# A change to a kernel

A Trainium2 kernel in raw Bass. Each change is traced through the code before it is run; then its result is given, and at the end why.

## The inputs

From the reference program:

~~~python
D_MODEL = 2048
BATCH = 1
SEQ = 256
DEPTH = 1
CTX_LEN = 256
GRID_W = 64
MIX_W = D_MODEL
HEAD_SIZE = 128
ATTN_W = MIX_W // 2
N_HEADS = ATTN_W // HEAD_SIZE
QK_NOPE = 128
QK_ROPE = 64
V_DIM = HEAD_SIZE
Q_RANK = D_MODEL // 4
KV_RANK = D_MODEL // 8
CONV_W = MIX_W - ATTN_W
CONV_GROUPS = CONV_W // HEAD_SIZE
N_GROUPS = MIX_W // HEAD_SIZE
FFN_DIM = ((8 * D_MODEL // 3 + 127) // 128) * 128
IN_COLS = Q_RANK + KV_RANK + QK_ROPE + 3 * CONV_W
ROPE_BASE = 10000.0
Q_BLOCK = 128
EPS = 1e-6
HEAD_DIM = 128
N_HEADS_MOBA = D_MODEL // (2 * HEAD_DIM)
N_HEADS_FOX = D_MODEL // (2 * HEAD_DIM)
MOBA_WIDTH = N_HEADS_MOBA * HEAD_DIM
FOX_WIDTH = N_HEADS_FOX * HEAD_DIM
MOBA_BLOCK = 256
MOBA_TOPK = 3
MOBA_Q_CHUNK = 64
FOX_Q_BLOCK = 128
D_FF = 4 * D_MODEL
RMS_EPS = 1e-6
IN_WIDTHS = (MOBA_WIDTH, MOBA_WIDTH, MOBA_WIDTH,
             FOX_WIDTH, FOX_WIDTH, FOX_WIDTH,
             N_HEADS_FOX,
             D_MODEL, D_MODEL)
D_IN = sum(IN_WIDTHS)
def setup_inputs(seed=0):
    out = dict(first_inputs(seed))
    for name, value in second_inputs(seed + 1).items():
        if name != "x":
            out[name + "_2"] = value
    return out
def setup_inputs(seed=0):
    import zlib
    import numpy as np
    out = dict(_drawn_inputs(seed))
    spreads = {}
    factors = {'g_mix_norm': 3.826,
     'g_q_a': 8.0,
     'g_kv_a': 4.476,
     'conv_b': 8.0,
     'g_mix_out': 4.066,
     'g_ffn_norm': 3.989,
     'ffn_conv_b': 8.0,
     'norm_mix_g_2': 5.412,
     'norm_mlp_g_2': 3.272,
     'norm_final_g_2': 2.77}
    for name, (base, spread) in spreads.items():
        noise = np.random.default_rng([zlib.crc32(name.encode()), seed]).standard_normal(out[name].shape)
        drawn = base * np.exp(spread * noise) if base else spread * noise
        out[name] = __import__('jax').numpy.asarray(drawn.astype(out[name].dtype))
    for name, factor in factors.items():
        out[name] = (out[name] * factor).astype(out[name].dtype)
    return out
~~~

## The kernel

This version passes the check below. Parts that the changes do not touch are left out, as marked.

~~~python
from contextlib import ExitStack, contextmanager
import numpy as np
import concourse.bass as bass
from concourse import mybir
P = 128
D = 2048
T = 256
KT = D // P
TB = T // P
GW = 512
KC = 2
CW = KC * GW
GC = KT // KC
NRAW = 8
NSPLIT = 4
NACC = 3
HEADS = 8
QR, KVR, ROPE = 512, 256, 64
FFN = 5504
FT = FFN // P
FF2 = 8192
HT = 16
EPS = 1e-6
MLA_SCALE = float((128 + 64) ** -0.5)
HEAD_SCALE = float(128 ** -0.5)
FAR = 1.0e30
ROOT_SCALE = 8192.0
ROOT_GUESS = float(0x5F3759DF - (1 << 30))
F32 = mybir.dt.float32
F32R = mybir.dt.float32r
I32 = mybir.dt.int32
ACT = mybir.ActivationFunctionType
ALU = mybir.AluOpType
AX = mybir.AxisListType.X
VEC_GROUPS = [
    [("c", 16), ("c_ctx", 16), ("b_ada", 96)],
    [("g_mix_norm", 16), ("g_q_a", 4), ("g_kv_a", 2), ("conv_w", 24), ("conv_b", 8), ("g_mix_out", 16),
# ... lines 38 to 74 left out
class Ledger:
# ... lines 76 to 78 left out
    def at(self, what, extra=0):
        base = self.n.get(what, 0) + extra
        return base + self.reg * self.per[what] if self.reg is not None and self.per.get(what) else base
# ... lines 82 to 94 left out
    def loop(self, trips):
# ... lines 96 to 102 left out
        assert self.name != "pe" or (self.n.get("mod_summed", 0) - start.get("mod_summed", 0)) % NACC == 0
# ... lines 104 to 114 left out
        per = self.per.get("hi_ready", 0) if self.reg is not None else 0
        return self.reg * per + self.end if per else self.end
    def raw_slot(self):
        return self.n.get("drained", 0) % NRAW
    def split_slot(self):
        return self.n.get("hi_ready", 0) % NSPLIT
    def loads(self):
        c = self.n.get("drained", 0)
        per = self.per.get("drained", 0) * 16 // NRAW if self.reg is not None else 0
        value = 16 * (c // NRAW + 1)
        return self.reg * per + value if per else value
STD = (CW,) * GC
KVG = (KC * (KVR + ROPE),) * GC
QBG = (KC * 384,) * 2
KVB = (CW,)
TAIL = (KC * 384,) * GC
WIDE = (CW,) * 6
# ... lines 132 to 138 stand in the diff
FILLS = [("x", tb, q) for tb in range(2) for q in range(4)] + ["roots"] + \
    [("ctx", tb, q) for tb in range(2) for q in range(4)] + ["vec a", "vec b"]
# ... lines 141 to 148 stand in the diff
PRJ = (CW,) * 4
CONV_COLS = [at + GW * i for i in range(2) for at in (1856, 2880, 832)]
F_AT, GA_AT, GB_AT = 6144, 6152, 8200
def program(nc, ins, consts, out, known, traced):
    with ExitStack() as ctx:
        def sb(name, shape, dt=F32, scope=ctx):
            return scope.enter_context(nc.sbuf_tensor(name, shape, dt))
        raw_in = [ctx.enter_context(nc.semaphore(f"raw_in{i}")) for i in range(NRAW)]
        def sem(name):
            return ctx.enter_context(nc.semaphore(name))
        s_hi_ready = sem("hi_ready")
        s_drained = sem("drained")
        s_chunk_used = sem("chunk_used")
        s_half_read = sem("half_read")
        s_const_in = sem("const_in")
        s_vec_in = sem("vec_in")
        s_x_in = sem("x_in")
# ... lines 166 to 181 left out
        s_turned = sem("turned")
        s_summed = sem("summed")
# ... lines 184 to 196 left out
        s_mod_summed = sem("mod_summed")
# ... lines 198 to 207 left out
        s_pt_turned = sem("pt_turned")
        s_pt_copied = sem("pt_copied")
        s_heads = sem("heads")
# ... lines 211 to 236 left out
        acc = sb("acc", [P, NACC, GW])
# ... lines 238 to 297 left out
        after = sb("after_sb", [P, TB, T], scope=sc2)
# ... lines 299 to 349 left out
        def _(sp):
# ... lines 351 to 364 left out
            def load_mod(chunks):
                for _ in range(chunks):
                    n = L.n.get("mod_chunks", 0)
                    load(W["w_ada"], KC * (n % GC), KC, (8 + n // GC) * GW, GW)
# ... lines 369 to 386 left out
            for g in range(8):
                for k in range(0, KT, KC):
                    load(W["w_ada"], k, KC, g * GW, GW)
                    if g > 0:
                        next(extra, None)
            for c, count in enumerate(KVG_SUMS):
                load(W["w_in"], KC * c, KC, QR, KVR + ROPE)
                load_mod(count)
            with_sum("w_in", 0, (1,) * GC)
# ... lines 396 to 398 left out
            for n, at in enumerate(CONV_COLS):
                with_sum("w_in", at, CONV_SUMS[n])
# ... lines 401 to 404 left out
            for g in range(4):
                for c, count in enumerate(WIDE_SUMS):
# ... lines 407 to 433 left out
            for s in range(4):
                for part in range(3):
                    group("w_in_2", (s // 2) * 3072 + part * 1024 + (s % 2) * GW)
# ... lines 437 to 522 left out
        def _(act):
# ... lines 524 to 545 left out
            def ahead(group, between=None, later=None, sums=0, side=None, third=None, split=split):
                L.end = L.n.get("hi_ready", 0)
                chunks = group
                for n, elems in enumerate(chunks):
                    if third and n == third[0]:
                        third[1]()
                    if side and n in side:
                        next(side[n], None)
                    if n == 4 and between:
                        between()
                    if n == 6 and later:
                        later()
                    split(elems)
                    L.add("drained", per(sums, n))
                if len(chunks) <= 4 and between:
                    between()
                if len(chunks) <= 4 and side and 4 in side:
                    next(side[4], None)
                if len(chunks) <= 6 and later:
                    later()
            def half():
                return halves[L.n.get("half_read", 0) % 2]
            def turn(k=1):
                L.add("half_read", k)
            def plain():
                turn()
            def squares(src, width=4 * T, after=None):
                act.wait_ge(s_half_read, L.at("half_read"))
                for j in range(src.shape[1] // width):
# ... lines 575 to 577 left out
                    if n >= 2:
                        act.wait_ge(s_summed, L.of("summed", ("sq", n - 2)))
# ... lines 580 to 582 left out
            def root(n, dst, d):
                act.wait_ge(s_summed, L.of("summed", ("sq", L.n["squared_x"] - 1)))
# ... lines 585 to 627 left out
            def x_tile(f):
                _, tb, q = FILLS[f]
                act.wait_ge(s_turned, L.of("turned", ("fill", f)))
# ... lines 631 to 640 left out
            for g in range(8):
                ahead(STD, turn if g > 0 else None, side={c: replies[GC * g + c] for c in range(GC) if GC * g + c in replies})
# ... lines 643 to 660 left out
            ahead(KVG, lambda: (turn(), next(both_norms)), None, KVG_SUMS, side={n: both_norms for n in (5, 6, 7)})
# ... lines 662 to 675 left out
            def conv_in(n):
                turn()
                if n % 3 == 1:
                    act.wait_ge(s_padded, L.of("padded", n))
                    for b in range(4):
                        i = 4 * (n // 3) + b
                        A(convt[:, b, :], zpad[:, b, 1:T + 1], ACT.Identity,
                          scale=col("conv_w", 8 + i), bias=col("conv_b", i)).then_inc(s_tapped, 1)
                        L.mark("tapped", ("c", n, b))
                if n % 3 == 2:
                    act.wait_ge(s_half_read, L.of("half_read", ("conv", n)))
                    A(squares1, convt[:], ACT.Square).then_inc(s_squared, 1)
                    L.mark("squared", ("conv", n // 3))
            def root_of(dst, src, d, summed, key):
                act.wait_ge(s_summed, L.of("summed", summed))
# ... lines 691 to 698 left out
            def conv_sums(n):
                act.wait_ge(s_summed, L.of("summed", ("conv", n)))
                A(conv_root[:, n, :], sum_bank[:, 0:8], ACT.Copy).then_inc(s_sums_read, 1)
                L.mark("sums_read", n)
                yield
            def conv_normed(n, part):
                for k in range(8 + 4 * n + 2 * part, 10 + 4 * n + 2 * part):
                    act.wait_ge(s_normed, L.of("normed", ("conv", n, part)))
                    A(mix[:, k, 0:T], convt[:, k % 4, :], ACT.Copy, scale=col("g_mix_out", k)).then_inc(s_rounded, 1)
                    L.mark("rounded", ("mix", k))
                yield
            def first_attention():
                for j in range(2 * HEADS + 3):
                    if 2 <= j <= 2 * HEADS + 1:
                        u = j - 2
                        act.wait_ge(s_heads, L.of("heads", ("mla", u)))
                        A(o1[:, u % 2, :], head_bank[:, 0:P], ACT.Square, scale=float(P ** -0.5) * ROOT_SCALE, accum_out=stat[:, 24 + u:25 + u]).then_inc(s_squared, 1)
                        L.mark("squared", ("head", u))
                    if 1 <= j <= 2 * HEADS:
                        u = j - 1
                        act.wait_ge(s_pt_turned, L.of("pt_turned", ("mla", u)))
# ... lines 720 to 731 left out
                    if j >= 3 and j % 2 == 0:
                        h = (j - 4) // 2
                        act.wait_ge(s_turned, L.of("turned", ("head", 2 * h + 1)))
                        A(mix[:, h, 0:T], head_bank[:, P:3 * P], ACT.Copy, scale=col("g_mix_out", h)).then_inc(s_rounded, 1)
                        L.mark("rounded", ("mix", h))
                    yield
            def softmax(tag, h, qb, dst):
                act.wait_ge(s_maxed, L.of("maxed", (tag, h, qb)))
                i = 2 * (h % 2) + qb
                A(dst, dst, ACT.Exp, bias=stat[:, i:i + 1], accum_out=stat[:, 8 + i:9 + i]).then_inc(s_expd, 1)
                L.mark("expd", (tag, h, qb))
            att1 = first_attention()
            ahead(STD, kv_in, None, 1)
            ahead(STD, q_in, None, 1, side={2: kv_root()})
            ahead(QBG, lambda: conv_in(0), split=split_pair)
            ahead(KVB, turn, side={0: q_root()})
            ahead(STD, lambda: turn(2), None, CONV_SUMS[1])
            ahead(QBG, lambda: conv_in(1), split=split_pair)
            ahead(KVB, turn)
            ahead(STD, lambda: turn(2), None, CONV_SUMS[2], side={6: att1})
            ahead(STD, lambda: conv_in(2), None, CONV_SUMS[3], side={1: att1, 4: att1, 6: att1})
# ... lines 753 to 765 stand in the diff
                    act.wait_ge(s_folded, L.of("folded", n - 2))
                else:
                    act.wait_ge(s_summed, L.of("summed", ("sq", n - 2)))
                if gain_of is None:
                    A(sq[:, n % 2, :], flat(xt)[:, g * 4 * T:(g + 1) * 4 * T], ACT.Square).then_inc(s_squared, 1)
                else:
                    for b in range(4):
                        ins_ = A(conv_y[n % 2][:, b, :], xt[:, 4 * g + b, :], ACT.Square, scale=gain_of(4 * g + b))
                    ins_.then_inc(s_squared, 1)
                L.mark("squared", n)
                L.add("squared_x")
            def into_ffn(g):
                turn()
                act.wait_ge(s_half_read, L.at("half_read"))
                square_x(g)
            def ffn_root():
                root_of(rstd[:, 0:T], sum_bank[:, 0:T], D, ("sq", L.n["squared_x"] - 1), "ffn")
# ... lines 783 to 838 left out
            def attend(tag, s):
                dst, heads = heads2[s // 2], range(4 * (s % 2), 4 * (s % 2) + 4)
                for j in range(6):
                    if j >= 2:
                        g = heads[j - 2]
                        act.wait_ge(s_heads, L.of("heads", (tag, g)))
                        A(dst[:, g, 0:T], head_bank[:, 0:T], ACT.Copy).then_inc(s_rounded, 1)
                        L.mark("rounded", (tag, g))
                    if 0 < j < 5:
                        g = heads[j - 1]
                        act.wait_ge(s_pt_turned, L.of("pt_turned", (tag, g)))
                        A(pt2[:, g % 2, :], turn_bank[:, 0:3 * P], ACT.Copy).then_inc(s_pt_copied, 1)
                        L.mark("pt_copied", (tag, g))
                    if j < 4:
                        h = heads[j]
# ... lines 854 to 907 left out
            for f in range(5):
# ... lines 909 to 911 left out
                elif f < 4:
# ... lines 913 to 919 left out
            def rows(g):
                for tb in range(TB):
                    act.wait_ge(s_turned, L.of("turned", ("out", g)))
# ... lines 923 to 939 left out
        def _(dve):
# ... lines 941 to 957 left out
            def sum_chunks(count):
                for _ in range(count):
                    dve.wait_ge(raw_in[L.raw_slot()], L.loads())
                    g, j = divmod(L.n.get("mod_chunks", 0), GC)
                    a = acc[:, g % NACC, :]
                    if j == 0 and g >= NACC:
                        dve.wait_ge(s_mod_summed, g - NACC + 1)
# ... lines 965 to 975 left out
                    L.mark("drained", ("mod", g) if j == GC - 1 else None)
# ... lines 977 to 979 left out
            def ahead(group, between=None, later=None, sums=0, side=None, third=None, split=split):
                L.end = L.n.get("hi_ready", 0)
                chunks = group
                for n, elems in enumerate(chunks):
                    if third and n == third[0]:
                        third[1]()
                    if side and n in side:
                        next(side[n], None)
                    if n == 4 and between:
                        between()
                    if n == 6 and later:
                        later()
                    split(elems)
                    sum_chunks(per(sums, n))
                if len(chunks) <= 4 and between:
                    between()
                if len(chunks) <= 4 and side and 4 in side:
                    next(side[4], None)
                if len(chunks) <= 6 and later:
                    later()
# ... lines 1000 to 1034 left out
            def fold_squares(k):
                for _ in range(k):
                    n = L.n.get("squared_x", 0)
                    dve.wait_ge(s_squared, L.of("squared", n))
                    if n - 2 in FOLDED:
                        dve.wait_ge(s_summed, L.of("summed", ("sq", n - 2)))
# ... lines 1041 to 1044 left out
            dve.wait_ge(s_turned, L.of("turned", "vec"))
# ... lines 1046 to 1051 left out
            def fill_taken(f):
                dve.wait_ge(s_turned, L.of("turned", ("fill", f)))
# ... lines 1054 to 1056 left out
                elif kind == "vec a":
                    n1 = VEC_ROWS[1]
                    ins_ = V.tensor_copy(vec[:, 1:3, 0:n1], bank_.rearrange("p (g n) -> p g n", n=P)[:, 0:2, 0:n1])
                elif kind == "vec b":
# ... lines 1061 to 1090 left out
            for g in range(8):
                ahead(STD, mod_rows if g > 0 else None, (lambda: mod_cols(4 * g - 4)) if g > 0 else None,
                      side={c: replies[GC * g + c] for c in range(GC) if GC * g + c in replies})
# ... lines 1094 to 1124 left out
            ahead(KVG, lambda: next(both_norms), None, KVG_SUMS, side={n: both_norms for n in (5, 6, 7)})
# ... lines 1126 to 1149 left out
            def kv_tokens():
                dve.wait_ge(s_turned, L.of("turned", "kv tokens"))
# ... lines 1152 to 1167 left out
            def mod(nth=1, b0=0):
                j = 4 * L.n.get("mod_summed", 0)
                L.add("mod_summed")
                dve.wait_ge(s_mod_summed, L.at("mod_summed"))
# ... lines 1172 to 1187 left out
            def conv_in(n):
                i = 4 * (n // 3)
                if n % 3 == 0:
                    taken(conv_y[0])
                    return
                dve.wait_ge(s_chunk_used, L.ended())
                if n % 3 == 1:
                    dve.wait_ge(s_half_read, L.at("half_read"))
                    tt(squares1, folded(half()), conv_y[0], ALU.mult).then_inc(s_half_read, 1)
                    L.mark("half_read")
                    dve.wait_ge(s_half_read, L.at("half_read"))
                    V.memset(stat[:, 63:64], 0.0).then_inc(s_padded, 1)
                    L.mark("padded", n)
                    for b in range(4):
                        dve.wait_ge(s_tapped, L.of("tapped", ("c", n, b)))
                        L.add("tapped")
                        V.scalar_tensor_tensor(convt[:, b, :], zpad[:, b, 0:T], col("conv_w", i + b),
                                               convt[:, b, :], ALU.mult, ALU.add).then_inc(s_dve_step, 1)
                        L.mark("dve_step")
                    dve.wait_ge(s_dve_step, L.at("dve_step"))
                    for b in range(4):
                        V.scalar_tensor_tensor(convt[:, b, :], zpad[:, b, 2:T + 2], col("conv_w", 16 + i + b),
                                               convt[:, b, :], ALU.mult, ALU.add).then_inc(s_dve_step, 1)
                        L.mark("dve_step")
                else:
                    dve.wait_ge(s_dve_step, L.at("dve_step"))
                    tt(convt[:], folded(half()), convt[:], ALU.mult).then_inc(s_half_read, 1)
                    L.mark("half_read", ("conv", n))
            def conv_normed(n, part):
                t = convt[:, 2 * part:2 * part + 2, :]
                dve.wait_ge(s_half_read, L.at("half_read"))
                dve.wait_ge(s_summed, L.of("summed", ("conv roots", n, part)))
                into_rows(tt(t, t, sum_bank.rearrange("p (a t) -> p a t", a=2), ALU.mult), ("conv", n, part))
                dve.wait_ge(s_normed, L.at("normed"))
                for k in range(8 + 4 * n + 2 * part, 10 + 4 * n + 2 * part):
                    dve.wait_ge(s_rounded, L.of("rounded", ("mix", k)))
                    V.scalar_tensor_tensor(mix[:, k, T:2 * T], convt[:, k % 4, :], col("g_mix_out", k),
                                           mix[:, k, 0:T].bitcast(F32), ALU.mult, ALU.subtract).then_inc(s_act_lo, 1)
                    L.mark("act_lo", ("mix", k))
                yield
# ... lines 1228 to 1237 left out
            def keys(p):
                dve.wait_ge(s_projected, L.of("projected", ("k1", p)))
                tt(ktt[:, p % 2].rearrange("p h (s t) -> p h s t", s=2), folded(half()).rearrange("p (h s) t -> p h s t", h=2),
                   rstd[:].rearrange("p (h s t) -> p h s t", h=1, s=2).to_broadcast([P, 2, 2, T]), ALU.mult).then_inc(s_half_read, 1)
                L.mark("half_read", ("k1", p))
# ... lines 1243 to 1247 left out
            def rotate(p):
                dve.wait_ge(s_rope_in, 32)
                dve.wait_ge(s_twin_in, 16)
                dve.wait_ge(s_projected, L.of("projected", ("rope", p)))
                bank_ = sum_bank if p < 3 else score_bank
                turns = [(qall[:, p % 2, 2, :], bank_[:, 0:T])]
                if p == 0:
                    turns.append((krope[:, 0:T], bank_[:, T:2 * T]))
                for x, swapped in turns:
                    tt(x, x, rope[:, 0, :], ALU.mult).then_inc(s_dve_step, 1)
                    L.mark("dve_step")
                    step(tt(swapped, swapped, rope[:, 1, :], ALU.mult))
                    ins_ = tt(x, x, swapped)
                    ins_.then_inc(s_stored_x, 1)
                    L.mark("stored_x", ("rope", p) if x is turns[-1][0] else None)
                yield
# ... lines 1264 to 1286 left out
            def onto_x(t, gate_of=None):
                if gate_of is mix_gate:
                    dve.wait_ge(s_mod_read, L.at("mod_read"))
                dve.wait_ge(s_chunk_used, L.ended())
                src = folded(half())
                if gate_of is None:
                    x4 = xt[:, bass.ds(t, 4), :]
                    ins_ = tt(x4, src, x4)
                else:
                    for b in range(4):
                        xb = xt[:, bass.ds(t + b, 1), :].rearrange("p a t -> p (a t)")
                        ins_ = V.scalar_tensor_tensor(xb, src[:, b, :], gate_of(t + b), xb, ALU.mult, ALU.add)
                ins_.then_inc(s_half_read, 1)
                L.mark("half_read")
            def mix_gate(t):
                return mod_f[:, bass.ds(t, 1)]
            def ffn_gate(t):
                return mod_f[:, bass.ds(t + 48, 1)]
            att1 = first_attention()
            ahead(STD, kv, None, 1, third=(3, kv_taken))
            ahead(STD, q_in, mod, 1, side={2: kv_root(), 7: kv_tokens()})
            ahead(QBG, lambda: conv_in(0), split=split_pair)
            ahead(KVB, lambda: queries(0), side={0: q_root()})
            ahead(STD, lambda: first_values(0), mod, CONV_SUMS[1], side={5: rotate(0)}, third=(1, lambda: keys(0)))
            ahead(QBG, lambda: conv_in(1), split=split_pair)
            ahead(KVB, lambda: queries(1))
            ahead(STD, lambda: first_values(1), mod, CONV_SUMS[2], side={5: rotate(1), 6: att1}, third=(1, lambda: keys(1)))
            ahead(STD, lambda: conv_in(2), mod, CONV_SUMS[3], side={1: att1, 4: att1, 6: att1})
            ahead(QBG, lambda: conv_in(3), split=split_pair, side={1: att1})
            ahead(KVB, lambda: queries(2))
            def both(*parts):
                for part in parts:
# ... lines 1319 to 1335 stand in the diff
                L.add("squared_x")
            def ffn_norm():
                mod()
                into_ffn(3)
                dve.wait_ge(s_mod_read, L.at("mod_read"))
                step(V.scalar_tensor_tensor(gain[:, :, 2], mod_f[:, 32:48], 1.0, cols("g_ffn_norm", 0, 16), ALU.add, ALU.mult))
                dve.wait_ge(s_half_read, L.at("half_read"))
                dve.wait_ge(s_root, L.of("root", "ffn"))
                step(V.reciprocal(rstd[:, 0:T], rstd[:, 0:T]))
                norm("hf", KT, xt, lambda k: gain[:, k, 2:3], hf, lambda k: mod_f[:, 16 + k:17 + k])
            ahead(LAST, lambda: onto_x(12, mix_gate))
            ahead(LAST, lambda: (into_ffn(0), mod()))
            for g in range(1, 3):
                ahead(LAST, lambda: into_ffn(g))
            ahead(STD, ffn_norm, None, UP_SUMS[0])
            def up(side, tile, nb=4):
                dve.wait_ge(s_chunk_used, L.ended())
                V.tensor_copy(zpad[:, 0:nb, 1:T + 1], folded(half())[:, 0:nb, :]).then_inc(s_half_read, 1)
# ... lines 1354 to 1370 left out
            for t in range(0, 2 * HT, 4):
# ... lines 1372 to 1374 left out
                ahead(STD, lambda: up(1, t),
                      lambda: (gated(t // HT, t % HT, 4, key), mod() if t + 4 in UP_MODS else None), 0 if last else UP_SUMS[t // 2 + 2])
            with L.loop(2) as i:
                for g in range(2):
                    ahead(STD, lambda: onto_x(i * 8 + 4 * g, ffn_gate))
# ... lines 1380 to 1384 left out
            for g in range(4):
                ahead(STD if g < 3 else DN11, lambda: onto_x(4 * g, ffn_gate))
# ... lines 1387 to 1402 left out
            def into_second(g):
                onto_x(4 * g, ffn_gate)
# ... lines 1405 to 1408 left out
            def roots():
                dve.wait_ge(s_summed, L.of("summed", ("sq", L.n["squared_x"] - 1)))
# ... lines 1411 to 1422 left out
            def token_roots():
                dve.wait_ge(s_turned, L.of("turned", "rtok"))
# ... lines 1425 to 1430 left out
            def attend(tag, s):
                dst, heads = heads2[s // 2], range(4 * (s % 2), 4 * (s % 2) + 4)
                for j in range(6):
                    if j < 4:
                        h = heads[j]
# ... lines 1436 to 1448 left out
                    if j >= 2:
                        g = heads[j - 2]
# ... lines 1451 to 1466 left out
            def gates():
                dve.wait_ge(s_turned, L.of("turned", "logits"))
# ... lines 1469 to 1519 left out
            def into_mlp(g):
                onto_x(4 * g)
# ... lines 1522 to 1524 left out
            def root_squared():
                dve.wait_ge(s_summed, L.of("summed", ("sq", L.n["squared_x"] - 1)))
# ... lines 1527 to 1541 left out
            for f in range(5):
# ... lines 1543 to 1546 left out
                elif f < 4:
# ... lines 1548 to 1579 left out
        def _(pe):
            L = Stream(pe, "pe", known, traced)
            mm = nc.tensor.matmul
            def half(ahead_=0):
                return halves[(L.n.get("half_read", 0) + ahead_) % 2]
            def mods_read():
                if L.mod_open:
                    pe.wait_ge(s_mod_read, L.at("mod_summed"))
                L.mod_open = False
            def free(turns=1):
                if L.n.get("half_read", 0) + turns > 2:
                    pe.wait_ge(s_half_read, L.at("half_read", turns - 2))
                mods_read()
            def mod(nth, b0=0):
                slot = L.n.get("mod_summed", 0) % NACC
                pe.wait_ge(s_drained, L.of("drained", ("mod", L.n.get("mod_summed", 0))))
                for b in range(4):
                    ins_ = mm(half(nth)[:, b0, b:b + 1], acc[:, slot, b * P:(b + 1) * P], ones[:, 0:1], start=True, stop=True)
# ... lines 1598 to 1603 stand in the diff
                L.add("drained")
                pe.wait_ge(s_drained, L.at("drained"))
                s = L.split_slot()
                return [w[:, s, :] for w in (whi, wlo)]
            def tiles(nk, width, ready=None, sums=0):
                for k0 in range(0, nk, KC):
                    if ready:
                        pe.wait_ge(s_act_lo, L.of("act_lo", ready(min(k0 + KC, nk) - 1)))
                    hi, lo = chunk(width)
                    L.add("drained", sums if isinstance(sums, int) else sums[k0 // KC])
                    n = min(KC, nk - k0)
                    for k in range(n):
                        at = slice(k * width, (k + 1) * width)
                        yield k0 + k, hi[:, at], lo[:, at], k == n - 1
            def block(o, b, hi, lo, x, k, nk):
                mm(o, hi, x[:, 0:T], start=(k == 0 and b % 2 == 0), stop=False, skip_group_check=True)
                mm(o, hi, x[:, T:2 * T], start=False, stop=False, skip_group_check=True)
                return mm(o, lo, x[:, 0:T], start=False, stop=(k == nk - 1), skip_group_check=True)
            def product(operands, nk=KT, width=GW, blocks=(0, P, 2 * P, 3 * P), ready=None, with_mod=False, sums=0,
                        side=None, done=None):
                free(len(operands))
                for k, hi, lo, last in tiles(nk, width, ready, sums):
                    if with_mod and k == KT // 2:
                        pe.wait_ge(s_half_read, L.at("half_read"))
                        mod(1)
# ... lines 1629 to 1631 left out
                    if last:
# ... lines 1633 to 1635 left out
                        for hook in side.get(k // KC, ()) if side else ():
                            next(hook)
# ... lines 1638 to 1658 left out
            def sums(chunks=4, width=T, n=None):
                free()
                per = 4 * T // width
                for c in range(chunks):
# ... lines 1663 to 1667 left out
                    ins_.then_inc(s_summed, 1)
                    L.mark("summed", ("sq", j))
# ... lines 1670 to 1673 left out
            nc.tensor.transpose(half()[:, 0, 0:P], vrows[:, 0, :], ident[:]).then_inc(s_turned, 1)
            L.mark("turned", "vec")
            turn()
            pe.wait_ge(s_filled, L.of("filled", "ones"))
            def fill(f):
# ... lines 1679 to 1681 left out
                elif f >= 12:
# ... lines 1683 to 1687 left out
                elif kind in ("vec a", "vec b"):
# ... lines 1689 to 1702 left out
                ins_.then_inc(s_turned, 1)
                L.mark("turned", ("fill", f))
# ... lines 1705 to 1715 left out
            def rows(g):
# ... lines 1717 to 1721 left out
                for k, hi, lo, last in tiles(KT, GW):
# ... lines 1723 to 1726 left out
                    if last:
# ... lines 1728 to 1730 left out
                        if GC * g + k // KC in fills:
                            next(fills[GC * g + k // KC])
# ... lines 1733 to 1736 left out
            def kv_sums():
# ... lines 1738 to 1741 left out
                ins_.then_inc(s_summed, 1)
                L.mark("summed", ("sq", n))
                L.add("squared")
                yield
            def kv_tokens():
# ... lines 1747 to 1749 left out
                ins_.then_inc(s_turned, 1)
                L.mark("turned", "kv tokens")
                yield
            def q_sums():
# ... lines 1754 to 1758 left out
                ins_.then_inc(s_summed, 1)
                L.mark("summed", ("sq", n))
# ... lines 1761 to 1791 left out
            def rotate(p):
                pe.wait_ge(s_rope_in, 32)
                pe.wait_ge(s_twin_in, 16)
                pe.wait_ge(s_half_read, L.of("half_read", ("q1", p)))
                if p == 0:
                    pe.wait_ge(s_normed, L.of("normed", "rq"))
                elif p == 2:
                    pe.wait_ge(s_sums_read, L.of("sums_read", 0))
                elif p == 3:
                    pe.wait_ge(s_expd, L.of("expd", ("mla", 11)))
                o = sum_bank if p < 3 else score_bank
                ins_ = mm(o[:, 0:T], swap[:], qall[:, p % 2, 2, :], start=True, stop=True, skip_group_check=True)
                if p == 0:
                    ins_ = mm(o[:, T:2 * T], swap[:], krope[:, 0:T], start=False, stop=True, skip_group_check=True)
                ins_.then_inc(s_projected, 1)
                L.mark("projected", ("rope", p))
                yield
            def conv_sums(n):
                if n == 0:
                    pe.wait_ge(s_stored_x, L.of("stored_x", ("rope", 1)))
                else:
                    pe.wait_ge(s_normed, L.of("normed", ("conv", 0, 1)))
                pe.wait_ge(s_squared, L.of("squared", ("conv", n)))
                for b in range(4):
                    for tb in range(TB):
                        i = TB * b + tb
                        ins_ = mm(sum_bank[:, i:i + 1], squares1[:, b, tb * P:(tb + 1) * P], ones[:, 0:1], start=True, stop=True)
                ins_.then_inc(s_summed, 1)
                L.mark("summed", ("conv", n))
                yield
            def conv_roots(n, part):
                if part == 1:
                    pe.wait_ge(s_normed, L.of("normed", ("conv", n, 0)))
                elif n == 0:
                    pe.wait_ge(s_stored_x, L.of("stored_x", ("rope", 2)))
                pe.wait_ge(s_conv_root, L.of("conv_root", n))
                for b in range(4):
                    i = 4 * part + b
                    ins_ = mm(sum_bank[:, b * P:(b + 1) * P], conv_root[:, 5 + n, i:i + 1].to_broadcast([P, P]), ident[:],
                              start=True, stop=True)
                ins_.then_inc(s_summed, 1)
                L.mark("summed", ("conv roots", n, part))
                yield
            def first_attention():
                for j in range(2 * HEADS + 3):
# ... lines 1837 to 1848 left out
                    if 1 <= j <= 2 * HEADS:
# ... lines 1850 to 1855 left out
                        ins_.then_inc(s_pt_turned, 1)
                        L.mark("pt_turned", ("mla", u))
                    if j >= 5 and j % 2 == 1:
                        pe.wait_ge(s_act_lo, L.of("act_lo", ("mix", (j - 5) // 2)))
                    if j >= 3:
                        u = j - 3
                        pe.wait_ge(s_heads_read, L.of("heads_read", ("mla", u)))
                        nc.tensor.transpose(head_bank[:, P + (u % 2) * P:2 * P + (u % 2) * P], o1[:, u % 2, :], ident[:])\
                            .then_inc(s_turned, 1)
                        L.mark("turned", ("head", u))
                    if 2 <= j <= 2 * HEADS + 1:
# ... lines 1867 to 1874 left out
                        ins_.then_inc(s_heads, 1)
                        L.mark("heads", ("mla", u))
                    yield
            def add_squares(count, first, last):
                for i in range(count):
                    n = L.n.get("squared", 0)
                    pe.wait_ge(s_squared, L.of("squared", n))
                    for b in range(4):
                        ins_ = mm(sum_bank[:, i * T:(i + 1) * T], ones[:], sq[:, n % 2, b * T:(b + 1) * T],
                                  start=(first and i + b == 0), stop=(last and b == 3), skip_group_check=True)
                    ins_.then_inc(s_summed, 1)
                    L.mark("summed", ("sq", n))
                    L.add("squared")
                yield
            def add_folded(count, first, last):
                for i in range(count):
                    n = L.n.get("squared", 0)
                    pe.wait_ge(s_folded, L.of("folded", n))
                    mm(sum_bank[:, i * T:(i + 1) * T], ones[:], folded_sq[:, n % 2, :], start=(first and i == 0), stop=last,
# ... lines 1894 to 1899 stand in the diff
                product(of(h1), with_mod=with_mod, sums=sums, side=side)
            product([(lambda k: h1[:, k, :], 0), (lambda k: hctx[:, k, :], 1)], width=KVR + ROPE, blocks=(0, P, KVR + ROPE - P),
                    ready=lambda n: ("hctx", n), sums=KVG_SUMS)
            conv({5: [kv_sums()]}, False)
            conv({2: [kv_tokens()], 5: [q_sums()]}, sums=CONV_SUMS[0])
            queries()
            key_values(0)
            conv({0: [rotate(0)]}, sums=CONV_SUMS[1])
            queries()
            key_values(1)
            conv({0: [rotate(1)], 1: [att1], 4: [att1], 7: [att1]}, sums=CONV_SUMS[2])
            conv({1: [att1], 3: [conv_sums(0)], 4: [att1], 7: [att1]}, sums=CONV_SUMS[3])
            queries()
            key_values(2)
            conv({0: [rotate(2)], 1: [att1], 3: [conv_roots(0, 0)], 4: [att1], 6: [conv_roots(0, 1)], 7: [att1]}, sums=CONV_SUMS[4])
            conv({1: [att1], 4: [att1], 7: [att1]}, sums=CONV_SUMS[5])
            queries()
            next(conv_sums(1))
            key_values(3)
            def wide(side, ready=None):
                product([(lambda k: mix[:, FIRST_TILES[k], :], 0)], len(FIRST_TILES), ready=ready, with_mod=True, sums=WIDE_SUMS, side=side)
            wide({0: [rotate(3)], 1: [conv_roots(1, 0)], 2: [att1], 3: [conv_roots(1, 1)], 4: [att1]}, lambda n: ("mix", FIRST_TILES[n]))
            wide({0: [att1], 2: [att1], 4: [att1]})
            wide({0: [att1], 2: [att1]})
            wide(None)
            def late_mod():
                pe.wait_ge(s_half_read, L.at("half_read"))
                mod(1)
# ... lines 1928 to 1936 left out
            next(add_squares(1, False, True))
# ... lines 1938 to 1972 left out
            def attend(tag, s):
                heads = range(4 * (s % 2), 4 * (s % 2) + 4)
                pe.wait_ge(s_half_read, L.of("half_read", ("k", s)))
                for j in range(6):
                    if j < 4:
                        h = heads[j]
                        if h > 0:
                            pe.wait_ge(s_maxed, L.of("maxed", (tag, h - 1, 1)))
                        elif tag == "fox":
                            pe.wait_ge(s_maxed, L.of("maxed", ("alibi", HEADS - 1, 1)))
                        score2(tag, h, s).then_inc(s_scores, 1)
                        L.mark("scores", (tag, h))
                    if 0 < j < 5:
                        g = heads[j - 1]
                        for qb in range(TB):
                            pe.wait_ge(s_probs, L.of("probs", (tag, g, qb)))
                        turn2(g).then_inc(s_pt_turned, 1)
                        L.mark("pt_turned", (tag, g))
                    if j > 1:
                        g = heads[j - 2]
                        if j == 2:
                            pe.wait_ge(s_half_read, L.of("half_read", ("v", s)))
                        pe.wait_ge(s_pt_copied, L.of("pt_copied", (tag, g)))
                        if g > 0:
                            pe.wait_ge(s_act_lo, L.of("act_lo", (tag, g - 1)))
                        elif tag == "fox":
# ... lines 1999 to 2004 stand in the diff
                for tb in range(TB):
                    ins_ = mm(sum_bank[:, tb:tb + 1], rstd[:, T + tb * P:T + (tb + 1) * P], ident[:, 0:1], start=True, stop=True)
                ins_.then_inc(s_turned, 1)
                L.mark("turned", "rtok")
                yield
            def turn_logits():
                pe.wait_ge(s_f_copied, 1)
                for tb in range(TB):
                    ins_ = nc.tensor.transpose(half(1)[:, 1, tb * HEADS:(tb + 1) * HEADS], logits[:, tb * P:(tb + 1) * P],
                                               ident[0:HEADS, 0:HEADS])
                ins_.then_inc(s_turned, 1)
                L.mark("turned", "logits")
                yield
            att = [attend("alibi" if s < 2 else "fox", s) for s in range(4)]
            for s in range(4):
                side = {} if s == 0 else {n: [att[s - 1]] for n in (1, 4, 7)}
                first_side = {5: [add_folded(2, False, True)]} if s == 0 else {**side, 3: [turn_logits()]} if s == 2 else side
# ... lines 2022 to 2047 left out
                product(of(merged), ready=(lambda n: ("merged", n // 4)) if g == 0 else None, side={5: [add_folded(1, g == 1, False)]} if g > 0 else None)
            for f in range(5):
                if f == 0:
                    for g in range(4):
                        product(of(hf), ready=(lambda n: ("hm", n)) if g == 0 else None,
                                side={5: [add_folded(1, False, True)]} if g == 0 else None)
                elif f < 4:
                    groups(4, hf, done="hf" if f == 3 else None)
                if 0 < f < 4:
                    pe.wait_ge(s_act_lo, L.of("act_lo", ("hid2", f - 1)))
                    groups(4, hid[(f - 1) % 2])
            def turn_out(g):
                pe.wait_ge(s_stored_x, L.of("stored_x", ("out", g)))
                for tb in range(TB):
                    if g > 0:
                        pe.wait_ge(s_scaled, L.of("scaled", ("row", g - 1, tb)))
                    for k in range(4):
                        ins_ = nc.tensor.transpose(halves[0][:, 2 + tb, k * P:(k + 1) * P],
# ... lines 2066 to 2071 stand in the diff
                product(of(hid[1]), side={5: [turn_out(g - 1)]} if g > 0 else None)
            for _ in turn_out(3):
                pass
INPUTS = ["x", "c", "ctx", "c_ctx", "w_ada", "b_ada", "g_mix_norm", "w_in", "g_q_a", "w_q_b", "g_kv_a", "w_kv_b",
          "conv_w", "conv_b", "g_mix_out", "w_out", "g_ffn_norm", "w_up", "ffn_conv_w", "ffn_conv_b", "w_down",
          "g_final", "norm_mix_g_2", "w_in_2", "b_forget_2", "w_proj_a_2", "w_proj_b_2", "w_out_2", "norm_mlp_g_2",
          "w_up_2", "w_down_2", "norm_final_g_2"]
def kernel(**inputs):
    import concourse.bacc as bacc
    from concourse.bass_utils import run_bass_kernel_spmd
    arrays = {f"in_{n}": np.ascontiguousarray(inputs[n]) for n in INPUTS}
    tables = {f"table_{n}": a for n, a in constants().items()}
    def trace(known):
        nc = bacc.Bacc("TRN2", target_bir_lowering=False, num_devices=1)
        ins = {n: nc.dram_tensor(f"in_{n}", arrays[f"in_{n}"].shape, F32, kind="ExternalInput").ap() for n in INPUTS}
        consts = {n[6:]: nc.dram_tensor(n, a.shape, F32, kind="ExternalInput").ap() for n, a in tables.items()}
        out = nc.dram_tensor("out", (1, T, D), F32, kind="ExternalOutput").ap()
        traced = {}
        program(nc, ins, consts, out, known, traced)
        return nc, traced
    known = {}
    for _ in range(3):
        nc, traced = trace(known)
        known, before = traced, known
    assert known == before
    r = run_bass_kernel_spmd(nc, [{**arrays, **tables}], core_ids=[0])
    return r.results[0]["out"]
~~~

## The check

Each version is built for the chip and then run in the instruction-level simulator with its race detector on. The run must end, and the outputs must be finite and agree with the reference within bounds. A version can fail by a data race, a semaphore race, a deadlock, NaN or inf, wrong values, a read of memory that it has not written, or a refusal by the build. The simulator fills memory that was never written with NaN and refuses most reads of bytes that still belong to an earlier tile.

## Change 1, to the kernel above

~~~diff
--- before.py
+++ after.py
@@ -132,7 +132,7 @@
 LAST = (CW,) * 2
 FIRST_TILES = (8, 9, 10, 11, 0, 1, 2, 3, 12, 13, 14, 15)
 LAST_TILES = (4, 5, 6, 7)
-WIDE_SUMS = (2, 1, 1, 2, 1, 1)
+WIDE_SUMS = (2, 1, 1, 1, 1, 1)
 LIGHT, HEAVY, NONE = (0, 0, 1, 1, 0, 0, 1, 1), (0, 0, 0, 1, 0, 0, 0, 0), (0,) * GC
 UP_SUMS = [NONE] + [LIGHT, HEAVY] * 6 + [(0, 0, 1, 1, 0, 0, 0, 0)] + [NONE] * 2
 UP_MODS = (8, 16, 20, 28)
@@ -141,8 +141,8 @@
 FILL_AT = list(range(10, 18)) + [33] + list(range(38, 46)) + [46, 47]
 X_SQUARES_AT = (22, 25, 28, 31)
 FOLDED = range(6, 18)
-KVG_SUMS = (0,) * 7 + (5,)
-CONV_SUMS = [(1,) * GC] * 2 + [(1, 1, 1, 1, 1, 1, 2, 2), (1,) * 7 + (2,)] + [(1,) * GC] * 2
+KVG_SUMS = (0,) * 7 + (4,)
+CONV_SUMS = [(1,) * GC, (1,) * 7 + (2,), (1, 2, 1, 2, 1, 2, 1, 2), (1, 2, 1, 1, 2, 1, 1, 2), (1,) * GC, (1,) * GC]
 PAIR_AFTER = {0: 0, 1: 1, 3: 2, 5: 3}
 DN11 = (CW,) * 5 + (GW,)
 FG = (KT * 8,)
@@ -753,13 +753,17 @@
             ahead(QBG, lambda: conv_in(3), split=split_pair, side={0: conv_sums(0), 1: att1})
             ahead(KVB, turn)
             ahead(STD, lambda: turn(2), None, CONV_SUMS[4], side={1: att1, 6: att1})
-            ahead(STD, lambda: conv_in(4), None, CONV_SUMS[5], side={0: conv_normed(0, 0), 1: att1, 3: conv_normed(0, 1), 4: att1, 6: att1})
+            ahead(STD, lambda: conv_in(4), None, CONV_SUMS[5], side={0: conv_normed(0, 0), 1: att1, 3: att1, 4: conv_normed(0, 1), 6: att1})
             ahead(QBG, lambda: conv_in(5), split=split_pair, side={1: att1})
             ahead(KVB, turn)
-            ahead(WIDE, lambda: turn(2), None, WIDE_SUMS, side={1: att1, 2: conv_sums(1), 4: conv_normed(1, 0), 5: conv_normed(1, 1)})
+            def both(*parts):
+                for part in parts:
+                    next(part)
+                yield
+            ahead(WIDE, lambda: turn(2), None, WIDE_SUMS, side={1: both(conv_sums(1), att1), 4: conv_normed(1, 0), 5: both(att1, conv_normed(1, 1))})
             ahead(WIDE, turn, None, WIDE_SUMS, side={1: att1, 3: att1, 5: att1})
             ahead(WIDE, turn, None, WIDE_SUMS, side={1: att1, 3: att1, 5: att1})
-            ahead(WIDE, turn, None, WIDE_SUMS, side={1: att1})
+            ahead(WIDE, turn, None, WIDE_SUMS)
             def square_x(g, gain_of=None):
                 n = L.n.get("squared_x", 0)
                 if n - 2 in FOLDED:
@@ -1319,17 +1323,17 @@
                     next(part)
                 yield
             ahead(STD, lambda: first_values(2), mod, CONV_SUMS[4], side={1: att1, 5: rotate(2), 6: att1}, third=(1, lambda: keys(2)))
-            ahead(STD, lambda: conv_in(4), mod, CONV_SUMS[5], side={0: conv_normed(0, 0), 1: att1, 3: conv_normed(0, 1), 4: att1, 6: att1})
+            ahead(STD, lambda: conv_in(4), mod, CONV_SUMS[5], side={0: conv_normed(0, 0), 1: att1, 3: att1, 4: conv_normed(0, 1), 6: att1})
             ahead(QBG, lambda: conv_in(5), split=split_pair, side={1: att1})
             ahead(KVB, lambda: queries(3))
             ahead(WIDE, lambda: first_values(3), None, WIDE_SUMS,
-                  side={1: att1, 3: rotate(3), 4: conv_normed(1, 0), 5: both(conv_normed(1, 1))}, third=(1, lambda: keys(3)))
+                  side={1: att1, 3: rotate(3), 4: conv_normed(1, 0), 5: both(att1, conv_normed(1, 1))}, third=(1, lambda: keys(3)))
             mod()
-            ahead(WIDE, lambda: onto_x(0, mix_gate), None, WIDE_SUMS, side={1: att1, 3: att1, 5: both(att1)})
+            ahead(WIDE, lambda: onto_x(0, mix_gate), None, WIDE_SUMS, side={1: att1, 3: att1, 5: att1})
             mod()
-            ahead(WIDE, lambda: onto_x(4, mix_gate), None, WIDE_SUMS, side={1: att1, 3: att1, 5: both(att1)})
+            ahead(WIDE, lambda: onto_x(4, mix_gate), None, WIDE_SUMS, side={1: att1, 3: att1, 5: att1})
             mod()
-            ahead(WIDE, lambda: onto_x(8, mix_gate), None, WIDE_SUMS, side={1: att1})
+            ahead(WIDE, lambda: onto_x(8, mix_gate), None, WIDE_SUMS)
             mod()
             def into_ffn(g):
                 onto_x(4 * g, mix_gate)
@@ -1598,6 +1602,7 @@
                 ins_.then_inc(s_mod_summed, 1)
                 L.mark("mod_summed")
                 L.mod_open = True
+                pe.wait_ge(s_mod_summed, L.at("mod_summed"))
             def turn(k=1):
                 L.add("half_read", k)
             def chunk(width):
@@ -1894,6 +1899,7 @@
                        skip_group_check=True).then_inc(s_summed, 1)
                     L.mark("summed", ("sq", n))
                     L.add("squared")
+                pe.wait_ge(s_summed, L.at("summed"))
                 yield
             att1 = first_attention()
             def conv(side=None, with_mod=True, sums=(1,) * GC):
@@ -1999,6 +2005,9 @@
                             pe.wait_ge(s_act_lo, L.of("act_lo", ("alibi", HEADS - 1)))
                         weighted2(g).then_inc(s_heads, 1)
                         L.mark("heads", (tag, g))
+                        pe.wait_ge(s_heads, L.at("heads"))
+                    elif j == 1:
+                        pe.wait_ge(s_pt_turned, L.at("pt_turned"))
                     yield
             def token_roots():
                 pe.wait_ge(s_root, L.of("root", "rr"))
@@ -2066,6 +2075,7 @@
                                                    xt[:, 4 * g + k, tb * P:(tb + 1) * P], ident[:])
                 ins_.then_inc(s_turned, 1)
                 L.mark("turned", ("out", g))
+                pe.wait_ge(s_turned, L.at("turned"))
                 yield
             pe.wait_ge(s_act_lo, L.of("act_lo", ("hid2", 3)))
             for g in range(4):
~~~

### Trace

1. The diff, in order.
- `WIDE_SUMS` goes from sum 8 to sum 7. It is used by SP, ACT, DVE and PE for the four wide products.
- `KVG_SUMS` last entry goes from 5 to 4. `CONV_SUMS` goes from sums 8, 8, 10, 9, 8, 8 to 8, 9, 12, 11, 8, 8. These place the mod chunks (`acc`, `raw_in`, `s_drained`, `s_mod_summed`).
- ACT: `conv_normed(0, 1)` moves to side 4 with `att1` at 3. In the first wide group `conv_sums(1)` moves to 1 together with `att1`, and `att1` is added at 5. The `att1` of the last wide group goes.
- DVE: the same moves; `both(att1)` becomes `att1`; the last group loses its side.
- PE: own-completion waits on `s_mod_summed` after `mod`, on `s_summed` in `add_folded`, on `s_heads` and `s_pt_turned` in `attend`, and on `s_turned` in `turn_out`.

2. Does the total number of mod chunks still match? Before: 5 + 8 (the first conv, `(1,)*GC`) + 51 + 32 = 96. After: 4 + 8 + 56 + 28 = 96. `UP_SUMS` adds 6 × (4 + 1) + 2 = 32, for 128 = 16 groups of 8, and (12288 − 4096)/512 = 16 column groups. The total is intact. SP, ACT, DVE and PE all index the same constants; the literal `1` for the first two STD groups on DVE equals `CONV_SUMS[0]`, which stays all ones.

3. Is each mod group drained before PE uses it? Cumulative chunks after each product, new: KVG 4, first conv 12, [0] 20, [1] 29, [2] 41, [3] 52, [4] 60, [5] 68, wide 75, 82, 89, 96. `conv({5: [kv_sums()]}, False)` has no mod; mod 0 is in [0], mod 1 in [1], up to mod 5 in [5], and mods 6 to 9 in the wide products. Mod n needs 8(n+1) chunks: mod 0 needs 8 of 12, mod 4 needs 40 of 52, mod 9 needs 80 of 89. That side closes.

4. Is each `acc` slot free in time? The DVE code is `g, j = divmod(L.n.get("mod_chunks", 0), GC)` and `if j == 0 and g >= NACC: dve.wait_ge(s_mod_summed, g - NACC + 1)`. Starting group g, at chunk index 8g, needs mod g − 3 finished by PE.
- Group 3, index 24, falls in [1] (20 to 28) at n=4 and needs mod 0, done in [0].
- Group 4, index 32, falls in [2] and needs mod 1, done in [1].
- Group 5, index 40, is the last chunk of [2], which runs 30, 32, 33, 35, 36, 38, 39, 41. It needs mod 2 from [2], and DVE's own `mod` at n=6 has already waited for it.
- Group 6, index 48: [3] runs 42, 44, 45, 46, 48, 49, so the index falls at n=5. It needs mod 3, issued by PE at chunk 4 of [3].
- Group 7, index 56: [4] starts at 52 with one chunk per trip, so n=0..3 take 52..55 and n=4 takes 56. It needs `s_mod_summed >= 5`, which is mod 4, issued inside [4].

5. Does the group 6 case close? PE in [3] has side `{1: [att1], 3: [conv_sums(0)], 4: ...}`. `conv_sums(0)` waits for `squared ("conv", 0)`, which ACT makes in `conv_in(2)` at n=4 after DVE's `conv_in(2)` at n=4. Both precede DVE's n=5 sum. `stored_x ("rope", 1)` is from product [2]. PE then reaches chunk 4 and issues mod 3, whose group 3 ended at chunk 32. Nothing printed there needs DVE past its n=5 sum, so this case closes.

6. Does the group 7 case close? In PE's product the hooks run with `if last:` by `side.get(k // KC, ())`, so the hook of chunk 3 runs at k=7. The mod runs at `if with_mod and k == KT // 2`, k=8, on the first tile of chunk 4. PE's side for [4] is `{0: [rotate(2)], 1: [att1], 3: [conv_roots(0, 0)], ...}`. `conv_roots(0, 0)` has part 0 and n 0, so it takes `pe.wait_ge(s_stored_x, L.of("stored_x", ("rope", 2)))`.

7. Who raises that count? DVE's `rotate(2)`, whose only place is `ahead(STD, lambda: first_values(2), mod, CONV_SUMS[4], side={1: att1, 5: rotate(2), 6: att1}, ...)`: side 5, run at the head of trip n=5. DVE's order is n=4: between, `split(4)`, `sum_chunks(1)`; then n=5: `next(side[5])`. The sum at n=4 is chunk 56, with j = 0 and g = 7, and waits `s_mod_summed >= 5`.

8. What can `s_mod_summed` be by then? Mods 0, 1, 2 and 3 from [0] to [3] give 4. The fifth is mod 4 in [4], behind the chunk 3 hook in PE's stream. PE holds at that hook for `("rope", 2)`; DVE reaches `rotate(2)` only after the sum that holds for mod 4. Could the stored-x count be met by another increment? It is a count in DVE's order, and DVE is stopped before its step. The Trainium skill's PSUM page says TensorE matmuls start and complete in program order, so PE cannot issue mod 4 past its wait.

9. Was this ring open before the change? Old cumulative counts were 5, 13, 21, 29, 39, 48, so [4] took 48..55 and index 56 fell to n=0 of [5], after mod 4. Chunk 48 at n=0 of [4] needed mod 3 from [3]. The new extra chunks in [1], [2] and [3] moved the start of group 7 to n=4 of [4]. The ring holds on every schedule.

10. The other places, briefly. [5] takes 60..67, with index 64 at n=4 needing mod 5 at PE chunk 4; its PE chunk 3 hook is `conv_roots`-free, `{1, 4, 7: att1}`, so it passes. The ACT and DVE moves of `conv_normed(0, 1)` to side 4 precede PE's `conv_roots(0, 1)` at chunk 6: DVE waits at n=4 for a PE step two chunks on, with `NSPLIT = 4` and splits 4 and 5 still to come. PE needs the split of chunk 6 before its hook at 6, so the ordering depends on which product it serves: DVE's `conv_normed(0, ·)` is in the [5] group, one product later, and is satisfied. The removed last `att1` is balanced by the one added in the first wide group; the generator has 19 steps.

11. The added PE waits name counts already issued by the same PE stream, so each is met once the matmul completes; they only order and cannot hang.

12. Weighing: the ring between PE's `conv_roots(0, 0)` in product [4] and DVE's sum of mod chunk 56 is certain, and no earlier fault was found. The forecast is that PE and DVE stop waiting for each other.

Verdict before the run: it deadlocks (chance of passing: 4 in 100).

### Result

The version deadlocked.

~~~text
DeadlockException: Deadlock detected!
simulate(): machine quiescent with 19 timeline(s) still parked — deadlock:
  core 0 I-13944: parked on SemWait { wait: SyncWait { sync_type: semaphore, id: 152, ant_name: Some("stored_x"), wait_mode: sem_ge_imm, wait_value: Some(15), wait_reg: None }, receive_overhead_ns: 12 }
  core 0 I-3206: parked on SemWait { wait: SyncWait { sync_type: semaphore, id: 135, ant_name: Some("squared"), wait_mode: sem_ge_imm, wait_value: Some(9), wait_reg: None }, receive_overhead_ns: 35 }
  core 0 I-4089: parked on SemWait { wait: SyncWait { sync_type: semaphore, id: 154, ant_name: Some("maxed"), wait_mode: sem_ge_imm, wait_value: Some(7), wait_reg: None }, receive_overhead_ns: 8 }
[cut]
~~~

## Trying a fix

Step 8 found this fault. PE's parked `stored_x` wait for 15 fits `conv_roots(0, 0)`, ahead of mod 4; DVE's sum of chunk 56 needs mod 4 before `rotate(2)`. The same slip stands in the first wide product: chunk 72 at n=3 needs mod 6, behind PE's unsplit chunk 4.

~~~diff
--- before.py
+++ after.py
@@ -133,5 +133,5 @@
 FIRST_TILES = (8, 9, 10, 11, 0, 1, 2, 3, 12, 13, 14, 15)
 LAST_TILES = (4, 5, 6, 7)
-WIDE_SUMS = (2, 1, 1, 1, 1, 1)
+WIDE_SUMS = (1, 1, 1, 1, 0, 3)
 LIGHT, HEAVY, NONE = (0, 0, 1, 1, 0, 0, 1, 1), (0, 0, 0, 1, 0, 0, 0, 0), (0,) * GC
 UP_SUMS = [NONE] + [LIGHT, HEAVY] * 6 + [(0, 0, 1, 1, 0, 0, 0, 0)] + [NONE] * 2
@@ -143,5 +143,5 @@
 FOLDED = range(6, 18)
 KVG_SUMS = (0,) * 7 + (4,)
-CONV_SUMS = [(1,) * GC, (1,) * 7 + (2,), (1, 2, 1, 2, 1, 2, 1, 2), (1, 2, 1, 1, 2, 1, 1, 2), (1,) * GC, (1,) * GC]
+CONV_SUMS = [(1,) * GC, (1,) * 7 + (2,), (1, 2, 1, 2, 1, 2, 1, 2), (1, 2, 1, 1, 2, 1, 1, 2), (1, 1, 1, 1, 0, 0, 2, 2), (1,) * GC]
 PAIR_AFTER = {0: 0, 1: 1, 3: 2, 5: 3}
 DN11 = (CW,) * 5 + (GW,)
~~~

Totals stay 8 and 7. Chunk 56 moves to n=6, behind `rotate(2)` and DVE's own wait for mod 4. Chunk 72 moves to n=5, after `split(4)`, `first_values(3)` and both `conv_normed(1, ·)` parts, so PE can issue mod 6. Chunks 80 and 88 also fall at n=5, after their products' fourth splits. The risk lies in the left-out load and attention lines, and in a race or deadlock beyond the old stop. Chance of passing: 77 in 100.

The patched version passed the check.

The run confirms the patched version in the simulator; it was not run on a chip. Moving chunk 56 cures the reported ring. The `WIDE_SUMS` hunk was not tested alone, but the printed lines show its ring too. No wait is added and the totals stay; given up is the even spread, so some chunks are summed later in their products. Ending `CONV_SUMS[3]` in 1 and `CONV_SUMS[4]` in 2 would also put chunk 56 behind `rotate(2)`.

## Why change 1 failed

The deciding rule is the code's own in-order waits: DVE may start mod group g only after PE has finished mod g - `NACC`, so the sum that starts a group must not stand ahead of a DVE step that PE needs before that mod. In the `CONV_SUMS[4]` product that step was `rotate(2)`.

The first wide product broke the same rule. It starts at chunk 68, and the sums (2, 1, 1, 1, 1, 1) place index 72, the start of group 9, at n=3. PE issues the mod it needs at `k == KT // 2`, inside chunk 4, which DVE had not yet split, nor had it reached `first_values(3)` at n=4.

Before the change, index 56 fell at n=0 of `CONV_SUMS[5]`, and index 72 at n=0 of the second wide product, after the `mod()` that already waits for that count. A chip would hang too, since the rings are in the kernel's semaphores; not run.

The trace in hindsight. The forecast was right. Steps 6 to 8 decided it, and step 9 correctly recounts why the earlier kernel escaped. Step 10 is false where it says the moves of `conv_normed(0, 1)` "precede PE's `conv_roots(0, 1)` at chunk 6": both engines run `conv_normed(0, 1)` in the `CONV_SUMS[5]` group, after that hook of the `CONV_SUMS[4]` product, and DVE's copy waits for its result. The same step partly corrects itself. It also leaves out index 72: step 3 checks the wide products for drained groups, but neither step 4 nor step 10 checks them for free `acc` slots, so the second ring was missed. The totals of 96 and 128, the index 56 and the 19 attention steps recount as stated. No deciding step rested on left-out lines. The patched version keeps the moved hooks and the added PE waits, so under the simulator those doubts are settled.

To carry over. When a change redistributes background chunks among products, recompute the exact trip at which each ring slot is reused, in every product up to the last, and check that the consumer's release does not sit behind a hook or an operand that waits for a later step of the producer's own stream.
